# A change to a kernel

A Trainium2 kernel in raw Bass. Each change is traced through the code before it is run; then its result is given, and at the end why.

## The inputs

From the reference program:

~~~python
D_MODEL = 1024
BATCH = 1
SEQ = 256
DEPTH = 1
N_MEM = 256
MAX_POS_OFFSET = 1024
BLOCK = 128
RMS_EPS = 1e-6
NEG_INF = -1e30
MLA_HEADS = 8
MLA_NOPE = 64
MLA_ROPE = 32
MLA_V = 64
MLA_QK_DIM = MLA_NOPE + MLA_ROPE
MLA_Q_RANK = 384
MLA_KV_RANK = 256
ROPE_THETA = 10000.0
MLA_WIDTH = MLA_HEADS * MLA_V
DIL_PAIRS = ((128, 1), (512, 4), (2048, 16))
DIL_GROUPS = 3
DIL_HEADS_PER_GROUP = 4
DIL_HEADS = DIL_GROUPS * DIL_HEADS_PER_GROUP
DIL_HEAD_DIM = 128
DIL_WIDTH = DIL_HEADS_PER_GROUP * DIL_HEAD_DIM
MEM_HEADS = 4
MEM_HEAD_DIM = 128
MEM_WIDTH = MEM_HEADS * MEM_HEAD_DIM
N_BRANCH = 3
D_FF = 2816
CONV_WIDTH = 3
OFF_Q = MLA_Q_RANK
OFF_KV = OFF_Q + MLA_KV_RANK
OFF_KR = OFF_KV + MLA_ROPE
OFF_DIL = OFF_KR + 3 * DIL_HEADS * DIL_HEAD_DIM
OFF_MEMQ = OFF_DIL + MEM_WIDTH
D_IN = OFF_MEMQ + N_BRANCH * D_MODEL
DEPTH_2 = 2
D_RG = D_MODEL
RG_HEADS = 8
RG_HEAD_DIM = D_RG // RG_HEADS
D_ML = D_MODEL
ML_HEADS = 4
ML_HEAD_DIM = D_ML // ML_HEADS
D_MIX = D_RG + D_ML
def setup_inputs(seed=0):
    out = dict(first_inputs(seed))
    for name, value in second_inputs(seed + 1).items():
        if name != "x":
            out[name + "_2"] = value
    return out
def setup_inputs(seed=0):
    import zlib
    import numpy as np
    out = dict(_drawn_inputs(seed))
    spreads = {}
    factors = {'mla_q_norm': 2.956,
     'g_mem': 3.526,
     'conv_b': 6.75,
     'norm_g_2': 8.0,
     'b_ada_2': 4.279,
     'rg_conv_b_2': 55.853,
     'rg_w_a_2': 5.336,
     'rg_b_a_2': 64.0,
     'rg_w_x_2': 2.813,
     'rg_b_x_2': 64.0,
     'rg_lambda_2': 2.944,
     'ml_conv_b_2': 8.0,
     'ml_w_if_2': 8.0,
     'ml_norm_g_2': 8.0,
     'final_g_2': 8.349}
    for name, (base, spread) in spreads.items():
        noise = np.random.default_rng([zlib.crc32(name.encode()), seed]).standard_normal(out[name].shape)
        drawn = base * np.exp(spread * noise) if base else spread * noise
        out[name] = __import__('jax').numpy.asarray(drawn.astype(out[name].dtype))
    for name, factor in factors.items():
        out[name] = (out[name] * factor).astype(out[name].dtype)
    return out
~~~

## The kernel

This version passes the check below. Parts that the changes do not touch are left out, as marked.

~~~python
from contextlib import ExitStack, contextmanager
import concourse.bass as bass
import numpy as np
from concourse import mybir
F32 = mybir.dt.float32
F32R = mybir.dt.float32r
I32 = mybir.dt.int32
ACT = mybir.ActivationFunctionType
ALU = mybir.AluOpType
AX = mybir.AxisListType
P = 128
S = 256
D = 1024
KD = D // P
# ... lines 15 to 17 left out
SLOTS = 4
HM, NOPE, ROPE, VM = 8, 64, 32, 64
KQ, KKV = 3, 2
GROUPS, HD, DH = 3, 4, 128
# ... lines 22 to 24 left out
KF = FF // P
LAYERS = 2
HR = 8
HL = 4
# ... lines 29 to 35 stand in the diff
    U[_n] = _at
    _at += _c
LAYER0 = _at
for _n, _c in _LAYER:
    U[_n] = _at
    _at += _c
PER_LAYER = _at - LAYER0
NU = LAYER0 + LAYERS * PER_LAYER
def _owners():
    own = ["a"] * NU
    def put(first, what):
        own[first:first + len(what)] = list(what)
# ... lines 48 to 52 left out
    put(U["wo"], "." * 7 + "a")
    put(U["up"], "v" * 2 * KF)
# ... lines 55 to 61 stand in the diff
OWNER = _owners()
TAKEN = {e: [sum(o == e for o in OWNER[:n + 1]) for n in range(NU)] for e in "av"}
LAYER_A = TAKEN["a"][LAYER0 + PER_LAYER] - TAKEN["a"][LAYER0]
# ... lines 65 to 83 left out
JOBS_MLA, JOBS_DIL, JOBS_MEM = range(0, HM), range(HM, HM + HD), range(HM + HD, HM + 2 * HD)
def affine(need, limit):
    for d in {b - a for a, b in zip(need, need[1:])} | {0}:
        a = max(x - d * i for i, x in enumerate(need))
        if all(a + d * i <= y for i, y in enumerate(limit)):
            return a, d
    raise ValueError(f"no line between {need} and {limit}")
def program(nc, w_units, w_ada, x_in, mem_in, pos_in, c_in, par1_in, par2_in, out):
    ctx = ExitStack()
    with ctx:
# ... lines 94 to 104 left out
        ar_m = sb("ar_m", [P, 12, S])
# ... lines 106 to 108 left out
        causal_t = sb("causal_t", [P, 384])
        ident = sb("ident", [P, P])
        ones = sb("ones", [P, P])
# ... lines 112 to 116 left out
        small = sb("small", [P, 64])
        tiny = sb("tiny", [P, 24])
        psum = ctx.enter_context(nc.psum_tensor("psum", [P, 8, 512], F32))
        eps = tiny[:, 0:1]
# ... lines 121 to 126 left out
        def c2(name, j=0, n=1):
            at = C2[name][0]
            return par2[:, at + j:at + j + n]
        def flat(ap):
            return ap.rearrange("p a b -> p (a b)")
# ... lines 132 to 153 left out
        late = ar_g[:, 0:6, :]
        z_up = ar_p[:, 0:1024].rearrange("p (r n) -> p r n", r=4)
        u_rg = ar_d[:, 0:8, :]
        xc = ar_d[:, 8:16, :]
        xm = ar_d[:, 16:24, :]
        so = ar_d[:, 24:32, :]
# ... lines 160 to 166 stand in the diff
        v_tok = flat(xm).rearrange("p (s n) -> p s n", s=2)
        sq_ml = xc
        row = [ar_p[0:HL, 2048 + S * i:2048 + S * (i + 1)] for i in range(5)]
        neg_row = flat(ar_m[0:HL, 8:10, :])
        gate_tok = small[:, 0:16].rearrange("p (s g) -> p s g", s=2)
        c_col = small[:, 16:24].rearrange("p (s h) -> p s h", s=2)
        w_ml = ar_p[:, 0:768].rearrange("p (r n) -> p r n", r=2)
        sw_ml = ar_p[:, 768:1536].rearrange("p (r n) -> p r n", r=2)
        floor_ml = ar_p[:, 1536:1792]
        den_ml = ar_p[:, 1792:2048]
# ... lines 177 to 180 left out
        def bank(b):
            return psum[:, b, :]
        def half(b, m):
            return psum[:, b, m * S:(m + 1) * S]
# ... lines 185 to 205 left out
        hi_done, lo_done, unit_used = sem("hi_done"), sem("lo_done"), sem("unit_used")
        taken = {"a": sem("taken_act"), "v": sem("taken_dve")}
# ... lines 208 to 228 left out
        dve_step, act_step, pool_step = sem("dve_step"), sem("act_step"), sem("pool_step")
# ... lines 230 to 233 left out
            def link(self, ins):
                self.n += 1
                ins.then_inc(self.sem, 1)
                self.eng.wait_ge(self.sem, self.off + self.n)
# ... lines 238 to 244 left out
        def taken_at(eng, n, loops=(), limit=None):
            for e in "av":
# ... lines 247 to 259 left out
                else:
# ... lines 261 to 263 left out
                    most = [min(most[i + n1 * j] - delta * j for j in range(n0)) for i in range(n1)]
# ... lines 265 to 268 left out
                eng.wait_ge(taken[e], value)
        def ring_free(eng, n, loops, start):
            turns, step = loops[-1][2], loops[-1][1]
            for e in "av":
# ... lines 273 to 279 stand in the diff
                    value = loops[0][0] * (TAKEN[e][n + loops[0][1]] - TAKEN[e][n]) + value
                eng.wait_ge(taken[e], value)
        def unit_of(n, loops=()):
# ... lines 283 to 285 left out
        def landed(n, loops=()):
# ... lines 287 to 291 left out
        def _(sp):
# ... lines 293 to 304 left out
            def modulation(k, slot):
                sp.wait_ge(ada_used, k + (-2))
                sp.dma_start(ada[:, slot, :], w_ada[bass.ds(k, 1)].rearrange("a p n -> p (a n)"))\
                    .then_inc(ada_in[slot], 16)
# ... lines 309 to 359 left out
        def _(a):
# ... lines 361 to 373 left out
            def ahead(n, loops=()):
                if n + 3 not in FIRST_UNITS:
                    hi(n + 3, loops)
            def product(n, loops=()):
                wait(unit_used, unit_of(n + 1, loops))
# ... lines 379 to 552 left out
            def up_turn(i, turns, first, direct):
                loops = ((i, 4, turns),)
                for r in range(4):
# ... lines 556 to 562 left out
                    a.activation(z_up[:, r, :], half(n % 4, 0), ACT.Identity,
                                 bias=c1("conv_b", i * 4 + (4 * first + r)),
                                 scale=c1("conv_w", i * 4 + (4 * first + r + 2 * 2 * KF))).then_inc(z_init, 1)
                    if r % 2:
                        taken_at(a, n - 1, loops)
                        a.activation(z_up[:, r - 1, :], z_up[:, r - 1, :], ACT.Silu).then_inc(silu_done, 1)
                wait(prod_done, i + (first + 1))
# ... lines 570 to 580 left out
            a.wait_ge(unit_used, U["down"])
# ... lines 582 to 586 left out
            with a.Fori(0, LAYERS) as lay:
# ... lines 588 to 592 left out
                a.activation(t8[0], t8[0], ACT.Exp, scale=-1.0).then_inc(sp_exp, 1)
# ... lines 594 to 599 left out
                for j in range(KD):
                    wait(tn_done, lay * KD + (SPLIT_BEFORE[N_LAYER] + j + 1))
                    a.activation(act[:, 16 + j, 0, :], tn[:, j, :], ACT.Identity,
                                 bias=mod[:, bass.ds(lay * 24 + j, 1)]).then_inc(nh_done, 1)
# ... lines 604 to 610 stand in the diff
                                     half(n % 4, 0), ACT.Identity,
# ... lines 612 to 622 stand in the diff
                                     half(n % 4, 0), ACT.Copy)
                        a.activation(xc[:, bass.ds(i * 4 + r, 1), :].rearrange("p a n -> p (a n)"),
                                     half(n % 4, 0), ACT.Identity,
# ... lines 626 to 671 stand in the diff
                ins.then_inc(rg_tanh, 1)
                a.wait_ge(rg_tanh, lay + 1)
                for q in range(2):
# ... lines 675 to 680 left out
                    ins.then_inc(taken["a"], 1)
# ... lines 682 to 686 left out
                for q in range(2):
# ... lines 688 to 692 left out
                    for b in range(2):
# ... lines 694 to 734 stand in the diff
            norm_std(N_FINAL, KD)
        @block.vector
        def _(v):
            step = Step(v, dve_step)
# ... lines 739 to 744 left out
            def ahead(n, loops=()):
                if n + 3 not in FIRST_UNITS:
                    lo(n + 3, loops)
            def act_lo(slot, src, count=1):
                return v.tensor_tensor(act[:, slot:slot + count, 1, :], src,
                                       act[:, slot:slot + count, 0, :].bitcast(F32), ALU.subtract)
# ... lines 751 to 755 left out
            def norm_split(n, k, src, gain, dst, slot):
                norm_rstd(n)
                for j in range(k + 1):
# ... lines 759 to 761 left out
                    if j:
                        v.wait_ge(nh_done, SPLIT_BEFORE[n] + j)
                        act_lo(slot + j - 1, dst[:, j - 1:j, :]).then_inc(nl_done, 1)
            def norm_add(n, gain):
# ... lines 766 to 770 left out
                v.tensor_tensor(x[:], x[:], tn[:], ALU.add).then_inc(res_done, 1)
# ... lines 772 to 980 left out
            with v.Fori(0, LAYERS) as lay, step.turns(lay, LAYERS, LINKS):
# ... lines 982 to 989 left out
                v.scalar_tensor_tensor(out=gain2, in0=mod[:, bass.ds(at, KD)], scalar=1.0,
                                       in1=c2("norm_g", 0, KD), op0=ALU.add, op1=ALU.mult).then_inc(dve_step, 1)
# ... lines 992 to 999 left out
                v.reciprocal(rstd[:], std[:]).then_inc(rstd_done, 1)
                v.wait_ge(rstd_done, lay + (N_LAYER + 1))
                for j in range(KD + 1):
# ... lines 1003 to 1005 left out
                    if j:
                        v.wait_ge(nh_done, lay * KD + (SPLIT_BEFORE[N_LAYER] + j))
                        v.scalar_tensor_tensor(out=act[:, 16 + j - 1, 1, :], in0=tn[:, j - 1, :],
# ... lines 1009 to 1019 stand in the diff
                                at = i * 4 + (C2[w][0] + (3 - shift) * KD + r)
                                tile = dst[:, bass.ds(i * 4 + r, 1), shift:S].rearrange("p a n -> p (a n)")
                                ins = v.scalar_tensor_tensor(out=tile, in0=psum[:, n % 4, 0:S - shift],
                                                             scalar=par2[:, bass.ds(at, 1)], in1=tile,
                                                             op0=ALU.mult, op1=ALU.add)
                                if shift < 3:
# ... lines 1026 to 1050 stand in the diff
                    n = U["mlk"] + q
                    ahead(n, (L,))
                    v.wait_ge(unit_used, unit_of(n + 1, (L,)))
                    for b in range(2):
                        ins = v.tensor_copy(k_ml[:, 4 * q + 2 * b:4 * q + 2 * b + 2, :],
                                            bank(2 * q + b).rearrange("p (h t) -> p h t", h=2))
                    ins.then_inc(taken["v"], 1)
# ... lines 1058 to 1089 stand in the diff
                link(v.scalar_tensor_tensor(out=f, in0=f, scalar=0.0, in1=e, op0=ALU.min, op1=ALU.subtract))
                link(v.memset(t, 1.0))
                link(v.tensor_tensor_scan(q, t, f, 0.0, ALU.mult, ALU.add))
                link(v.tensor_tensor(li, li, q, ALU.subtract))
                link(v.tensor_tensor_scan(f, t, li, 0.0, ALU.mult, ALU.max))
# ... lines 1095 to 1148 stand in the diff
            v.wait_ge(std_done, N_FINAL + 1)
            v.reciprocal(rstd[:], std[:]).then_inc(rstd_done, 1)
# ... lines 1151 to 1155 left out
        def _(t):
            def mm3(out_ap, wh, wl, rh, rl, start, stop):
                t.matmul(out_ap, wh, rh, start=start, stop=False, skip_group_check=True)
                t.matmul(out_ap, wh, rl, start=False, stop=False, skip_group_check=True)
                return t.matmul(out_ap, wl, rh, start=False, stop=stop, skip_group_check=True)
            def unit(n, loops=(), limit=True):
                t.wait_ge(lo_done, unit_of(n + 1, loops))
            def wide(n, loops=()):
                r = n % SLOTS
                return (w_hi[:, r, :].rearrange("p (k m) -> p k m", k=8),
                        w_lo[:, r, :].rearrange("p (k m) -> p k m", k=8))
            def tile_product(n, slot, loops=()):
                unit(n, loops)
                wh, wl = wide(n)
                for k in range(KD):
                    ins = mm3(half(n % 4, 0), wh[:, k, :], wl[:, k, :], act[:, slot + k, 0, :],
                              act[:, slot + k, 1, :], k == 0, k == KD - 1)
                ins.then_inc(unit_used, 1)
            def value_pair(n, slot, loops=()):
                for u in range(2):
# ... lines 1176 to 1185 left out
                    ins.then_inc(unit_used, 1)
# ... lines 1187 to 1363 left out
            for b in range(3):
                for q in range(4):
# ... lines 1366 to 1374 left out
                    ins.then_inc(unit_used, 1)
# ... lines 1376 to 1387 left out
                      1, total=KF)
            norm_sum(N_FFN_OUT, sq, KD)
# ... lines 1390 to 1427 stand in the diff
                                  for w in (w_hi, w_lo))
                        for h in range(2):
                            for m in range(2):
                                for k in range(2):
                                    s = slot + 4 * u + 2 * h + k
                                    ins = mm3(half(first + 2 * u + h, m), wh[:, h, k, m * P:m * P + P],
# ... lines 1434 to 1513 stand in the diff
                    elif k >= 8 and k % 2 == 0:
                        t.wait_ge(yl_done, lay * 6 + (2 + (k - 8) // 2 + 1))
# ... lines 1516 to 1522 stand in the diff
def _tile_columns(w):
    k, n = w.shape
    return w.reshape(k // P, P, n // P, P).transpose(2, 1, 0, 3).reshape(n // P, P, k)
def _pack_units(i):
# ... lines 1527 to 1530 left out
    def put(a):
        units.append(np.ascontiguousarray(a, np.float32))
# ... lines 1533 to 1566 left out
    g, v = _tile_columns(up[:, :FF]), _tile_columns(up[:, FF:])
    put(np.stack([g, v], 1).reshape(2 * KF, P, UNIT))
# ... lines 1569 to 1580 stand in the diff
    return out
def _col(a):
    return np.ascontiguousarray(a.reshape(-1, P).T)
def _pack_params(i):
    par1 = np.zeros((P, NP1), np.float32)
    def put(par, cols, name, a):
        at, n = cols[name]
        assert a.shape == (P, n), (name, a.shape, n)
        par[:, at:at + n] = a
# ... lines 1590 to 1602 left out
    for lay in range(LAYERS):
# ... lines 1604 to 1635 left out
~~~

## The check

Each version is built for the chip and then run in the instruction-level simulator with its race detector on. The run must end, and the outputs must be finite and agree with the reference within bounds. A version can fail by a data race, a semaphore race, a deadlock, NaN or inf, wrong values, a read of memory that it has not written, or a refusal by the build. The simulator fills memory that was never written with NaN and refuses most reads of bytes that still belong to an earlier tile.

## Change 1, to the kernel above

~~~diff
--- before.py
+++ after.py
@@ -29,7 +29,7 @@
 RG_C = 8.0
 _ORDER = (("memk", 4), ("memv", 4), ("latent", 6), ("qk", 24), ("v", 12), ("uq", 4), ("ukvk", 1), ("ukvv", 1),
           ("memq", 4), ("gates", 24), ("branch", 12), ("wo", 8), ("up", 2 * KF), ("down", KF))
-_LAYER = (("in", 40), ("rg", 2), ("mlq", 2), ("mlk", 2), ("mlv", 2), ("out", 16))
+_LAYER = (("conv", 16), ("rg", 2), ("z", 8), ("mlq", 2), ("mlk", 2), ("mlv", 2), ("late", 16), ("out", 16))
 U = {}
 _at = 0
 for _n, _c in _ORDER:
@@ -55,7 +55,7 @@
     put(U["down"], "." * (KF - 1) + "a")
     for lay in range(LAYERS):
         o = lay * PER_LAYER
-        put(U["in"] + o, "v" * 16)
+        put(U["conv"] + o, "v" * 16)
         put(U["mlk"] + o, "v" * 2)
         put(U["out"] + o, "." * 16)
     return own
@@ -160,7 +160,8 @@
         zy = ar_g[:, 0:16, :]
         k_ml = ar_g[:, 16:24, :]
         q_ml = ar_m[:, 0:8, :]
-        rg_r = xc
+        rg_r = so
+        rg_sq = xc
         rg_t = ar_p[:, 0:2048].rearrange("p (a b) -> p a b", b=S)
         rg_i = (ar_m[:, 8:12, :], ar_d[:, 32:36, :])
         v_ml = u_rg
@@ -273,7 +274,13 @@
                 need = [TAKEN[e][n - 3 + step * i] for i in range(1, turns)]
                 if need[-1] <= TAKEN[e][start - 1]:
                     continue
-                a, d = affine(need, [TAKEN[e][n - 1 + step * i] for i in range(1, turns)])
+                most = [TAKEN[e][n - 1 + step * i] for i in range(1, turns)]
+                if turns == 2:
+                    need, most = [TAKEN[e][n - 3]] + need, [TAKEN[e][n - 1]] + most
+                    a, d = affine(need, most)
+                    a += d
+                else:
+                    a, d = affine(need, most)
                 assert 0 < a - d <= TAKEN[e][n - 1]
                 value = loops[-1][0] * d + (a - d)
                 if len(loops) == 2:
@@ -604,7 +611,7 @@
                 with a.Fori(0, 2) as i:
                     loops = (L, (i, 4, 2))
                     for r in range(4):
-                        n = U["in"] + r
+                        n = U["conv"] + r
                         ahead(n, loops)
                         product(n, loops)
                         a.activation(u_rg[:, bass.ds(i * 4 + r, 1), :].rearrange("p a n -> p (a n)"),
@@ -612,11 +619,15 @@
                                      bias=par2[:, bass.ds(i * 4 + (C2["rg_b"][0] + r), 1)],
                                      scale=par2[:, bass.ds(i * 4 + (C2["rg_w"][0] + 3 * KD + r), 1)])\
                             .then_inc(z_init, 1)
+                taken_at(a, U["conv"] + 7, (L,))
+                for h in range(2):
+                    a.activation(act[:, 8 + 4 * h:12 + 4 * h, 0, :], u_rg[:, 4 * h:4 * h + 4, :], ACT.Copy)\
+                        .then_inc(xs_hi, 1)
                 a.wait_ge(nl_done, lay * KD + SPLIT_BEFORE[N_LAYER + 1])
                 with a.Fori(0, 2) as i:
                     loops = (L, (i, 4, 2))
                     for r in range(4):
-                        n = U["in"] + 8 + r
+                        n = U["conv"] + 8 + r
                         ahead(n, loops)
                         product(n, loops)
                         a.activation(xm[:, bass.ds(i * 4 + r, 1), :].rearrange("p a n -> p (a n)"),
@@ -626,46 +637,34 @@
                                      bias=par2[:, bass.ds(i * 4 + (C2["ml_b"][0] + r), 1)],
                                      scale=par2[:, bass.ds(i * 4 + (C2["ml_w"][0] + 3 * KD + r), 1)])\
                             .then_inc(z_init, 1)
-                taken_at(a, U["in"] + 15, (L,))
+                ahead(U["rg"], (L,))
+                ahead(U["rg"] + 1, (L,))
+                product(U["rg"], (L,))
+                for h in range(HR):
+                    ins = a.activation(rg_i[h // 4][:, h % 4, :], half(h // 2, h % 2), ACT.Sigmoid, bias=c2("b_x", h))
+                ins.then_inc(taken["a"], 1)
+                product(U["rg"] + 1, (L,))
+                for h in range(HR):
+                    ins = a.activation(rg_r[:, h, :], half(4 + h // 2, h % 2), ACT.Sigmoid, bias=c2("b_a", h))
+                ins.then_inc(taken["a"], 1)
+                taken_at(a, U["conv"] + 15, (L,))
+                for h in range(2):
+                    a.activation(act[:, 4 * h:4 * h + 4, 0, :], xm[:, 4 * h:4 * h + 4, :], ACT.Copy)\
+                        .then_inc(xs_hi, 1)
                 a.activation(xc[:], xc[:], ACT.Silu).then_inc(xc_silu, 1)
+                a.wait_ge(xc_silu, lay + 1)
                 for h in range(2):
-                    a.activation(act[:, 8 + 4 * h:12 + 4 * h, 0, :], u_rg[:, 4 * h:4 * h + 4, :], ACT.Copy)\
+                    a.activation(act[:, 8 + 4 * h:12 + 4 * h, 0, :], xc[:, 4 * h:4 * h + 4, :], ACT.Copy)\
                         .then_inc(xs_hi, 1)
-                with a.Fori(0, 4) as i:
-                    loops = (L, (i, 4, 4))
+                with a.Fori(0, 2) as i:
+                    loops = (L, (i, 4, 2))
                     for r in range(4):
-                        n = U["in"] + 16 + r
+                        n = U["z"] + r
                         ahead(n, loops)
                         product(n, loops)
                         a.activation(zy[:, bass.ds(i * 4 + r, 1), :].rearrange("p a n -> p (a n)"),
                                      half(n % 4, 0), ACT.Silu).then_inc(taken["a"], 1)
-                for h in range(2):
-                    a.activation(act[:, 4 * h:4 * h + 4, 0, :], xm[:, 4 * h:4 * h + 4, :], ACT.Copy)\
-                        .then_inc(xs_hi, 1)
-                with a.Fori(0, 2) as i:
-                    loops = (L, (i, 4, 2))
-                    for r in range(4):
-                        n = U["in"] + 32 + r
-                        ahead(n, loops)
-                        product(n, loops)
-                        a.activation(so[:, bass.ds(i * 4 + r, 1), :].rearrange("p a n -> p (a n)"),
-                                     half(n % 4, 0), ACT.Sigmoid).then_inc(taken["a"], 1)
-                a.wait_ge(xc_silu, lay + 1)
-                for h in range(2):
-                    a.activation(act[:, 16 + 4 * h:20 + 4 * h, 0, :], xc[:, 4 * h:4 * h + 4, :], ACT.Copy)\
-                        .then_inc(xs_hi, 1)
-                ahead(U["rg"], (L,))
-                ahead(U["rg"] + 1, (L,))
-                product(U["rg"], (L,))
-                a.wait_ge(xs_lo, lay * 6 + 6)
-                for h in range(HR):
-                    ins = a.activation(rg_r[:, h, :], half(4 + h // 2, h % 2), ACT.Sigmoid, bias=c2("b_a", h))
-                ins.then_inc(taken["a"], 1)
-                product(U["rg"] + 1, (L,))
-                for h in range(HR):
-                    ins = a.activation(rg_i[h // 4][:, h % 4, :], half(h // 2, h % 2), ACT.Sigmoid, bias=c2("b_x", h))
-                ins.then_inc(taken["a"], 1)
-                a.wait_ge(taken["a"], lay * LAYER_A + (TAKEN["a"][U["rg"] + 1]))
+                a.wait_ge(taken["a"], lay * LAYER_A + TAKEN["a"][U["rg"] + 1])
                 a.wait_ge(sp_done, lay * 2 + 2)
                 for h in range(HR):
                     ins = a.activation(rg_t[:, h, :], rg_r[:, h, :], ACT.Tanh, scale=soft[:, h:h + 1])
@@ -694,41 +693,56 @@
                         ins = a.activation(v_ml[:, 4 * q + 2 * b:4 * q + 2 * b + 2, :],
                                            bank(4 + 2 * q + b).rearrange("p (h t) -> p h t", h=2), ACT.Copy)
                     ins.then_inc(taken["a"], 1)
+                def gate_tiles(*tiles):
+                    for m in tiles:
+                        n = U["late"] + m
+                        ahead(n, (L,))
+                        product(n, (L,))
+                        if m < KD:
+                            ins = a.activation(zy[:, KD + m, :], half(n % 4, 0), ACT.Silu)
+                        else:
+                            ins = a.activation(so[:, m - KD, :], half(n % 4, 0), ACT.Sigmoid)
+                        ins.then_inc(taken["a"], 1)
+                gate_tiles(0, 1)
                 a.wait_ge(rg_arg, lay * 2 + 2)
                 a.activation(rg_t[:], rg_t[:], ACT.Sqrt).then_inc(rg_sqrt, 1)
                 for q in range(4):
                     a.wait_ge(vt_ready, lay * 4 + (q + 1))
-                    a.activation(v_tok[:, q // 2, (q % 2) * 512:(q % 2 + 1) * 512], bank(q), ACT.Copy)\
+                    a.activation(v_tok[:, q // 2, (q % 2) * 512:(q % 2 + 1) * 512], bank(4 + q), ACT.Copy)\
                         .then_inc(vt_copied, 1)
+                gate_tiles(2, 3)
                 a.wait_ge(f_abs, lay + 1)
                 a.activation(row[2], row[2], ACT.Exp, scale=-1.0).then_inc(f_exp, 1)
+                gate_tiles(4, 5, 6, 7)
                 a.wait_ge(yr_done, lay * 5 + 1)
                 for h in range(2):
                     a.activation(act[:, 8 + 4 * h:12 + 4 * h, 0, :], zy[:, 4 * h:4 * h + 4, :], ACT.Copy)\
                         .then_inc(yh_done, 1)
                 for h in range(HL):
+                    gate_tiles(8 + 2 * h, 9 + 2 * h)
                     a.wait_ge(wm_ready, lay * HL + (h + 1))
                     a.activation(w_ml[:, h % 2, 0:256], w_ml[:, h % 2, 0:256], ACT.Exp, bias=c_col[:, 0, h:h + 1])
                     a.activation(w_ml[:, h % 2, 256:384], w_ml[:, h % 2, 256:384], ACT.Exp,
                                  bias=c_col[:, 1, h:h + 1]).then_inc(we_ready, 1)
                     if h:
                         a.wait_ge(cell_done, lay * HL + h)
-                    a.activation(floor_ml, half(2 + h % 2, 1), ACT.Exp).then_inc(floor_ready, 1)
+                    a.activation(floor_ml, half(5, 1), ACT.Exp).then_inc(floor_ready, 1)
                 for h in range(HL):
                     a.wait_ge(cell_done, lay * HL + (h + 1))
                     a.activation(sq_ml[:, 2 * h:2 * h + 2, :], so[:, 2 * h:2 * h + 2, :], ACT.Square)\
                         .then_inc(hsq_done, 1)
+                for m in range(3):
+                    ahead(U["out"] + m, (L,))
                 for h in range(HL):
                     a.wait_ge(hss_done, lay * HL + (h + 1))
-                    ins = a.activation(sq_ml[:, 2 * h, :], half(4 + h, 0), ACT.Sqrt, bias=eps, scale=1.0 / 256)
-                    ins.then_inc(hstd_done, 1)
-                for m in range(2):
-                    ahead(U["out"] + m, (L,))
+                    a.activation(sq_ml[:, 2 * h, :], half(4 + h, 0), ACT.Sqrt, bias=eps, scale=1.0 / 256)\
+                        .then_inc(hstd_done, 1)
                 for h in range(HL):
                     a.wait_ge(yr_done, lay * 5 + (h + 2))
                     a.activation(act[:, 2 * h:2 * h + 2, 0, :], zy[:, 8 + 2 * h:10 + 2 * h, :], ACT.Copy)\
                         .then_inc(yh_done, 1)
-                for m in range(2, 13):
+                    ahead(U["out"] + 3 + h, (L,))
+                for m in range(7, 13):
                     ahead(U["out"] + m, (L,))
             a.wait_ge(res_done, LAYERS + 2)
             norm_square(N_FINAL, x, sq, KD)
@@ -1009,11 +1023,17 @@
                                                scalar=mod[:, bass.ds(lay * 24 + (j - 1), 1)],
                                                in1=act[:, 16 + j - 1, 0, :].bitcast(F32), op0=ALU.add,
                                                op1=ALU.subtract).then_inc(nl_done, 1)
+                def split(which, slot, src):
+                    for h in range(2):
+                        v.wait_ge(xs_hi, lay * 6 + (2 * which + h + 1))
+                        act_lo(slot + 4 * h, src[:, 4 * h:4 * h + 4, :], 4).then_inc(xs_lo, 1)
                 for part, (dst, w) in enumerate(((u_rg, "rg_w"), (xc, "ml_w"))):
+                    if part:
+                        split(0, 8, u_rg)
                     with v.Fori(0, 2) as i, step.turns(i, 2, 8):
                         loops = (L, (i, 4, 2))
                         for r in range(4):
-                            n = U["in"] + 8 * part + r
+                            n = U["conv"] + 8 * part + r
                             ahead(n, loops)
                             v.wait_ge(z_init, lay * 16 + (i * 4 + (2 * KF + 8 * part + r + 1)))
                             for shift in (1, 2, 3):
@@ -1026,25 +1046,17 @@
                                     link(ins)
                                 else:
                                     ins.then_inc(taken["v"], 1)
-                def split(which, slot, src):
-                    for h in range(2):
-                        v.wait_ge(xs_hi, lay * 6 + (2 * which + h + 1))
-                        act_lo(slot + 4 * h, src[:, 4 * h:4 * h + 4, :], 4).then_inc(xs_lo, 1)
-                split(0, 8, u_rg)
-                with v.Fori(0, 4) as i:
-                    for r in range(4):
-                        ahead(U["in"] + 16 + r, (L, (i, 4, 4)))
-                split(1, 0, xm)
-                with v.Fori(0, 2) as i:
-                    for r in range(4):
-                        ahead(U["in"] + 32 + r, (L, (i, 4, 2)))
-                split(2, 16, xc)
                 ahead(U["rg"], (L,))
                 ahead(U["rg"] + 1, (L,))
-                v.wait_ge(taken["a"], lay * LAYER_A + TAKEN["a"][U["rg"] + 1])
+                split(1, 0, xm)
+                split(2, 8, xc)
+                v.wait_ge(taken["a"], lay * LAYER_A + TAKEN["a"][U["rg"]])
                 for h in range(2):
                     ins = v.tensor_tensor(rg_i[h], rg_i[h], u_rg[:, 4 * h:4 * h + 4, :], ALU.mult)
                 ins.then_inc(rg_arg, 1)
+                with v.Fori(0, 2) as i:
+                    for r in range(4):
+                        ahead(U["z"] + r, (L, (i, 4, 2)))
                 for q in range(2):
                     ahead(U["mlq"] + q, (L,))
                 for q in range(2):
@@ -1058,32 +1070,35 @@
                 for q in range(2):
                     ahead(U["mlv"] + q, (L,))
                 v.wait_ge(rg_exp, lay + 1)
-                link(v.tensor_tensor(xm[:], rg_r[:], rg_r[:], ALU.mult))
-                v.scalar_tensor_tensor(out=flat(rg_t), in0=flat(xm), scalar=1.0, in1=flat(rg_t), op0=ALU.add,
+                link(v.tensor_tensor(rg_sq[:], rg_r[:], rg_r[:], ALU.mult))
+                v.scalar_tensor_tensor(out=flat(rg_t), in0=flat(rg_sq), scalar=1.0, in1=flat(rg_t), op0=ALU.add,
                                        op1=ALU.mult).then_inc(rg_arg, 1)
+                for m in range(2):
+                    ahead(U["late"] + m, (L,))
+                v.wait_ge(gt_ready, lay + 1)
+                for blk in range(2):
+                    ins = v.tensor_tensor(gate_tok[:, blk, :], psum[:, 4, 8 * blk:8 * blk + 8], c2("b_if", 0, 8),
+                                          ALU.add)
+                ins.then_inc(gt_done, 1)
+                ahead(U["late"] + 2, (L,))
                 v.wait_ge(rg_sqrt, lay + 1)
                 for h in range(2):
                     ins = v.tensor_tensor(rg_i[h], rg_i[h], rg_t[:, 4 * h:4 * h + 4, :], ALU.mult)
                 link(ins)
+                v.wait_ge(gr_ready, lay + 1)
+                li, f, e, t, q = row
+                v.tensor_copy(li, psum[0:HL, 5, 0:S])
+                link(v.tensor_copy(f, psum[0:HL, 5, S:2 * S]))
+                v.scalar_tensor_tensor(out=e, in0=f, scalar=-1.0, in1=f, op0=ALU.mult, op1=ALU.max)\
+                    .then_inc(f_abs, 1)
+                ahead(U["late"] + 3, (L,))
                 for h in range(HR):
                     ins = v.tensor_tensor_scan(rg_t[:, h, :], rg_r[:, h, :], rg_i[h // 4][:, h % 4, :], 0.0,
                                                ALU.mult, ALU.add)
                 link(ins)
                 v.tensor_tensor(zy[:, 0:8, :], zy[:, 0:8, :], rg_t[:], ALU.mult).then_inc(yr_done, 1)
-                v.wait_ge(gt_ready, lay + 1)
-                for blk in range(2):
-                    ins = v.tensor_tensor(gate_tok[:, blk, :], psum[:, 6, 8 * blk:8 * blk + 8], c2("b_if", 0, 8),
-                                          ALU.add)
-                ins.then_inc(gt_done, 1)
-                v.wait_ge(gr_ready, lay + 1)
-                li, f, e, t, q = row
-                v.tensor_copy(li, psum[0:HL, 7, 0:S])
-                link(v.tensor_copy(f, psum[0:HL, 7, S:2 * S]))
-                v.scalar_tensor_tensor(out=e, in0=f, scalar=-1.0, in1=f, op0=ALU.mult, op1=ALU.max)\
-                    .then_inc(f_abs, 1)
-                for h in range(2):
-                    v.wait_ge(yh_done, lay * 6 + (h + 1))
-                    act_lo(8 + 4 * h, zy[:, 4 * h:4 * h + 4, :], 4).then_inc(yl_done, 1)
+                for m in (4, 5):
+                    ahead(U["late"] + m, (L,))
                 v.wait_ge(f_exp, lay + 1)
                 poly = neg_row[:, 0:S]
                 log1p(e, e, t, q, poly)
@@ -1095,54 +1110,64 @@
                 v.tensor_scalar(neg_row[:, 0:S], f, -1.0, None, ALU.mult)
                 v.scalar_tensor_tensor(out=neg_row[:, S:2 * S], in0=f, scalar=-1.0, in1=q, op0=ALU.mult,
                                        op1=ALU.subtract).then_inc(rows_done, 1)
+                for m in (6, 7):
+                    ahead(U["late"] + m, (L,))
                 v.wait_ge(cc_ready, lay + 1)
-                v.tensor_copy(small[:, 16:24], psum[:, 6, 0:8]).then_inc(cc_done, 1)
+                v.tensor_copy(small[:, 16:24], psum[:, 7, 0:8]).then_inc(cc_done, 1)
                 def decay(h):
                     v.wait_ge(mb_ready, lay * HL + (h + 1))
-                    v.tensor_tensor(w_ml[:, h % 2, 0:256], half(2 + h % 2, 0), causal_t[:, 0:256], ALU.add)
-                    v.tensor_tensor(w_ml[:, h % 2, 256:384], psum[:, 2 + h % 2, 128:256], causal_t[:, 256:384],
+                    v.tensor_tensor(w_ml[:, h % 2, 0:256], half(5, 0), causal_t[:, 0:256], ALU.add)
+                    v.tensor_tensor(w_ml[:, h % 2, 256:384], psum[:, 5, 128:256], causal_t[:, 256:384],
                                     ALU.add).then_inc(wm_ready, 1)
                 decay(0)
+                for h in range(2):
+                    v.wait_ge(yh_done, lay * 6 + (h + 1))
+                    act_lo(8 + 4 * h, zy[:, 4 * h:4 * h + 4, :], 4).then_inc(yl_done, 1)
                 for h in range(HL):
+                    ahead(U["late"] + 8 + 2 * h, (L,))
+                    ahead(U["late"] + 9 + 2 * h, (L,))
+                    v.wait_ge(st_ready, lay * HL + (h + 1))
+                    v.wait_ge(we_ready, lay * HL + (h + 1))
+                    v.scalar_tensor_tensor(out=sw_ml[:, h % 2, :], in0=psum[:, 4, 0:384], scalar=256 ** -0.5,
+                                           in1=w_ml[:, h % 2, :], op0=ALU.mult, op1=ALU.mult)\
+                        .then_inc(sw_ready, 1)
                     if h + 1 < HL:
                         decay(h + 1)
-                    v.wait_ge(st_ready, lay * HL + (h + 1))
-                    v.wait_ge(we_ready, lay * HL + (h + 1))
-                    v.scalar_tensor_tensor(out=sw_ml[:, h % 2, :], in0=psum[:, h % 2, 0:384], scalar=256 ** -0.5,
-                                           in1=w_ml[:, h % 2, :], op0=ALU.mult, op1=ALU.mult)\
-                        .then_inc(sw_ready, 1)
                     v.wait_ge(num_ready, lay * HL + (h + 1))
                     v.wait_ge(floor_ready, lay * HL + (h + 1))
-                    link(v.tensor_tensor(den_ml, half(6 + h % 2, 0), floor_ml, ALU.max))
-                    link(v.scalar_tensor_tensor(out=den_ml, in0=half(6 + h % 2, 0), scalar=-1.0,
+                    link(v.tensor_tensor(den_ml, half(7, 0), floor_ml, ALU.max))
+                    link(v.scalar_tensor_tensor(out=den_ml, in0=half(7, 0), scalar=-1.0,
                                                 in1=den_ml, op0=ALU.mult, op1=ALU.max))
                     link(v.reciprocal(den_ml, den_ml))
                     for dv in range(2):
-                        ins = v.tensor_tensor(ar_m[:, 10 + dv, :], half(4 + h % 2, dv), den_ml, ALU.mult)
+                        ins = v.tensor_tensor(ar_m[:, 10 + dv, :], half(6, dv), den_ml, ALU.mult)
                     link(ins)
+                    taken_at(v, U["late"] + 9 + 2 * h, (L,))
                     v.tensor_tensor(so[:, 2 * h:2 * h + 2, :], so[:, 2 * h:2 * h + 2, :], ar_m[:, 10:12, :],
                                     ALU.mult).then_inc(cell_done, 1)
+                for m in range(3):
+                    ahead(U["out"] + m, (L,))
                 v.wait_ge(cell_done, lay * HL + HL)
-                for h in range(HL):
-                    v.wait_ge(hstd_done, lay * HL + (h + 1))
-                    link(v.reciprocal(den_ml, sq_ml[:, 2 * h, :]))
-                    for dv in range(2):
-                        m = 2 * h + dv
-                        ins = v.scalar_tensor_tensor(out=so[:, m, :], in0=so[:, m, :], scalar=c2("head_g", m),
-                                                     in1=den_ml, op0=ALU.mult, op1=ALU.mult)
-                    link(ins)
-                    zh = zy[:, 8 + 2 * h:10 + 2 * h, :]
-                    v.tensor_tensor(zh, zh, so[:, 2 * h:2 * h + 2, :], ALU.mult).then_inc(yr_done, 1)
-                for m in range(2):
-                    ahead(U["out"] + m, (L,))
-                for h in range(HL):
-                    v.wait_ge(yh_done, lay * 6 + (h + 3))
-                    act_lo(2 * h, zy[:, 8 + 2 * h:10 + 2 * h, :], 2).then_inc(yl_done, 1)
-                for m in range(2, 13):
+                for h in range(HL + 1):
+                    if h < HL:
+                        v.wait_ge(hstd_done, lay * HL + (h + 1))
+                        link(v.reciprocal(den_ml, sq_ml[:, 2 * h, :]))
+                        for dv in range(2):
+                            m = 2 * h + dv
+                            ins = v.scalar_tensor_tensor(out=so[:, m, :], in0=so[:, m, :], scalar=c2("head_g", m),
+                                                         in1=den_ml, op0=ALU.mult, op1=ALU.mult)
+                        link(ins)
+                        zh = zy[:, 8 + 2 * h:10 + 2 * h, :]
+                        v.tensor_tensor(zh, zh, so[:, 2 * h:2 * h + 2, :], ALU.mult).then_inc(yr_done, 1)
+                    if h:
+                        v.wait_ge(yh_done, lay * 6 + (h + 2))
+                        act_lo(2 * h - 2, zy[:, 6 + 2 * h:8 + 2 * h, :], 2).then_inc(yl_done, 1)
+                        ahead(U["out"] + 2 + h, (L,))
+                for m in range(7, 13):
                     ahead(U["out"] + m, (L,))
                 v.wait_ge(unit_used, unit_of(U["out"] + 16, (L,)))
                 for m in range(KD):
-                    ins = v.scalar_tensor_tensor(out=x[:, m, :], in0=half(4 + m // 2, m % 2),
+                    ins = v.scalar_tensor_tensor(out=x[:, m, :], in0=half(m // 2, m % 2),
                                                  scalar=mod[:, bass.ds(lay * 24 + (16 + m), 1)], in1=x[:, m, :],
                                                  op0=ALU.mult, op1=ALU.add)
                 ins.then_inc(res_done, 1)
@@ -1390,38 +1415,38 @@
             with t.Fori(0, LAYERS) as lay:
                 L = (lay, PER_LAYER, LAYERS)
                 norm_sum(N_LAYER, sq, KD, lay + N_LAYER)
-                for first, turns in ((0, 4), (16, 6)):
+                for name, turns in (("conv", 4), ("z", 2)):
+                    if name == "z":
+                        for u in range(2):
+                            n = U["rg"] + u
+                            unit(n, (L,))
+                            if u == 0:
+                                t.wait_ge(xs_lo, lay * 6 + 2)
+                                taken_at(t, U["conv"] + 15, (L,))
+                            wh, wl = wide(n)
+                            for h in range(HR):
+                                ins = mm3(half(4 * u + h // 2, h % 2), wh[:, h, :], wl[:, h, :],
+                                          act[:, 8 + h, 0, :], act[:, 8 + h, 1, :], True, True)
+                            ins.then_inc(unit_used, 1)
                     with t.Fori(0, turns) as i:
                         loops = (L, (i, 4, turns))
                         for r in range(4):
-                            n = U["in"] + first + r
-                            if r == 0 and first:
-                                taken_at(t, U["in"] + first - 1, (L,))
+                            n = U[name] + r
+                            if r == 0 and name == "z":
+                                taken_at(t, U["rg"], (L,))
                             elif r == 0:
                                 t.wait_ge(nl_done, lay * KD + SPLIT_BEFORE[N_LAYER + 1])
-                            ring_free(t, n, loops, U["in"] + first)
+                            ring_free(t, n, loops, U[name])
                             tile_product(n, 16, loops)
-                for u in range(2):
-                    n = U["rg"] + u
-                    unit(n, (L,))
-                    if u == 0:
-                        t.wait_ge(xs_lo, lay * 6 + 2)
-                    else:
-                        taken_at(t, U["in"] + 39, (L,))
-                    wh, wl = wide(n)
-                    for h in range(HR):
-                        ins = mm3(half((4 if u == 0 else 0) + h // 2, h % 2), wh[:, h, :], wl[:, h, :],
-                                  act[:, 8 + h, 0, :], act[:, 8 + h, 1, :], True, True)
-                    ins.then_inc(unit_used, 1)
-                for name, slot, first in (("mlq", 16, 4), ("mlk", 16, 0), ("mlv", 0, 4)):
+                for name, slot, first in (("mlq", 8, 4), ("mlk", 8, 0), ("mlv", 0, 4)):
                     for u in range(2):
                         n = U[name] + u
                         unit(n, (L,))
                         if name == "mlq":
-                            taken_at(t, U["rg"], (L,))
+                            taken_at(t, U["rg"] + 1, (L,))
                             t.wait_ge(xs_lo, lay * 6 + 6)
                         elif name == "mlk":
-                            taken_at(t, U["rg"] + 1, (L,))
+                            taken_at(t, U["z"] + 7, (L,))
                         else:
                             taken_at(t, U["mlq"] + u, (L,))
                         wh, wl = (w[:, n % SLOTS, :].rearrange("p (h k m) -> p h k m", h=2, k=2)
@@ -1434,80 +1459,92 @@
                                               wl[:, h, k, m * P:m * P + P], act[:, s, 0, :], act[:, s, 1, :],
                                               k == 0, k == 1)
                         ins.then_inc(unit_used, 1)
+                def gate_tiles(*tiles):
+                    for m in tiles:
+                        n = U["late"] + m
+                        taken_at(t, n - 3, (L,))
+                        tile_product(n, 16, (L,))
+                gate_tiles(0, 1)
                 taken_at(t, U["mlv"] + 1, (L,))
                 for q in range(4):
                     for c in range(4):
-                        ins = t.transpose(psum[:, q, c * P:c * P + P],
+                        ins = t.transpose(psum[:, 4 + q, c * P:c * P + P],
                                           v_ml[:, 4 * (q % 2) + c, (q // 2) * P:(q // 2) * P + P], ident[:])
                     ins.then_inc(vt_ready, 1)
+                t.wait_ge(vt_copied, lay * 4 + 1)
                 for blk in range(2):
                     for c in range(24):
                         src = (q_ml, k_ml, v_ml)[c // 8]
-                        ins = t.matmul(psum[:, 6, 8 * blk:8 * blk + 8], src[:, c % 8, blk * P:blk * P + P],
+                        ins = t.matmul(psum[:, 4, 8 * blk:8 * blk + 8], src[:, c % 8, blk * P:blk * P + P],
                                        c2("w_if", 8 * c, 8), start=c == 0, stop=c == 23, skip_group_check=True)
                 ins.then_inc(gt_ready, 1)
+                gate_tiles(2)
+                t.wait_ge(vt_copied, lay * 4 + 2)
+                t.wait_ge(gt_done, lay + 1)
+                for blk in range(2):
+                    for part in range(2):
+                        ins = t.transpose(psum[0:HL, 5, part * S + blk * P:part * S + blk * P + P],
+                                          gate_tok[:, blk, 4 * part:4 * part + 4], ident[:])
+                ins.then_inc(gr_ready, 1)
                 def ml_scores(h):
-                    if h == 0:
-                        t.wait_ge(vt_copied, lay * 4 + 4)
-                    if h >= 2:
-                        t.wait_ge(sw_ready, lay * HL + (h - 1))
+                    if h:
+                        t.wait_ge(sw_ready, lay * HL + h)
                     for k in range(2):
                         m = 2 * h + k
-                        t.matmul(psum[:, h % 2, 0:256], k_ml[:, m, 0:128], q_ml[:, m, :], start=k == 0,
+                        t.matmul(psum[:, 4, 0:256], k_ml[:, m, 0:128], q_ml[:, m, :], start=k == 0,
                                  stop=False, skip_group_check=True)
                     for k in range(2):
                         m = 2 * h + k
-                        ins = t.matmul(psum[:, h % 2, 256:384], k_ml[:, m, 128:256], q_ml[:, m, 128:256],
+                        ins = t.matmul(psum[:, 4, 256:384], k_ml[:, m, 128:256], q_ml[:, m, 128:256],
                                        start=False, stop=k == 1, skip_group_check=True)
                     ins.then_inc(st_ready, 1)
+                def spread(h):
+                    if h:
+                        t.wait_ge(floor_ready, lay * HL + h)
+                    t.matmul(bank(5), ident[0:HL, h:h + 1].to_broadcast([HL, P]), neg_row, start=True,
+                             stop=True).then_inc(mb_ready, 1)
                 ml_scores(0)
-                ml_scores(1)
-                t.wait_ge(gt_done, lay + 1)
-                for blk in range(2):
-                    for part in range(2):
-                        ins = t.transpose(psum[0:HL, 7, part * S + blk * P:part * S + blk * P + P],
-                                          gate_tok[:, blk, 4 * part:4 * part + 4], ident[:])
-                ins.then_inc(gr_ready, 1)
+                gate_tiles(3, 4, 5, 6, 7)
+                t.wait_ge(vt_copied, lay * 4 + 4)
                 t.wait_ge(rows_done, lay + 1)
                 for blk in range(2):
-                    ins = t.matmul(psum[:, 6, 4 * blk:4 * blk + 4], row[0][:, blk * P:blk * P + P],
+                    ins = t.matmul(psum[:, 7, 4 * blk:4 * blk + 4], row[0][:, blk * P:blk * P + P],
                                    ident[0:HL, 0:HL], start=True, stop=True, skip_group_check=True)
                 ins.then_inc(cc_ready, 1)
-                def spread(h):
-                    if h >= 2:
-                        t.wait_ge(floor_ready, lay * HL + (h - 1))
-                    t.matmul(bank(2 + h % 2), ident[0:HL, h:h + 1].to_broadcast([HL, P]), neg_row, start=True,
-                             stop=True).then_inc(mb_ready, 1)
                 spread(0)
-                t.wait_ge(cc_done, lay + 1)
                 for h in range(HL):
+                    gate_tiles(8 + 2 * h, 9 + 2 * h)
                     if h + 1 < HL:
                         spread(h + 1)
-                    if h + 1 < HL and h >= 1:
-                        ml_scores(h + 1)
                     t.wait_ge(sw_ready, lay * HL + (h + 1))
-                    if h >= 2:
-                        t.wait_ge(cell_done, lay * HL + (h - 1))
+                    if h:
+                        t.wait_ge(cell_done, lay * HL + h)
+                    else:
+                        t.wait_ge(cc_done, lay + 1)
                     sw = sw_ml[:, h % 2, :]
                     for dv in range(2):
                         c = 256 * h + 128 * dv
-                        t.matmul(half(4 + h % 2, dv), v_tok[:, 0, c:c + P], sw[:, 0:256], start=dv == 0, stop=False,
+                        t.matmul(half(6, dv), v_tok[:, 0, c:c + P], sw[:, 0:256], start=dv == 0, stop=False,
                                  skip_group_check=True)
-                        t.matmul(psum[:, 4 + h % 2, dv * S + 128:dv * S + 256], v_tok[:, 1, c:c + P],
+                        t.matmul(psum[:, 6, dv * S + 128:dv * S + 256], v_tok[:, 1, c:c + P],
                                  sw[:, 256:384], start=False, stop=True, skip_group_check=True)
-                    t.matmul(psum[:, 6 + h % 2, 0:256], ones[:], sw[:, 0:256], start=True, stop=False,
+                    t.matmul(psum[:, 7, 0:256], ones[:], sw[:, 0:256], start=True, stop=False,
                              skip_group_check=True)
-                    t.matmul(psum[:, 6 + h % 2, 128:256], ones[:], sw[:, 256:384], start=False, stop=True,
+                    t.matmul(psum[:, 7, 128:256], ones[:], sw[:, 256:384], start=False, stop=True,
                              skip_group_check=True).then_inc(num_ready, 1)
-                t.wait_ge(cell_done, lay * HL + HL)
-                for h in range(HL):
-                    t.wait_ge(hsq_done, lay * HL + (h + 1))
-                    for k in range(2):
-                        ins = t.matmul(half(4 + h, 0), ones[:], sq_ml[:, 2 * h + k, :], start=k == 0, stop=k == 1)
-                    ins.then_inc(hss_done, 1)
-                t.wait_ge(hstd_done, lay * HL + HL)
+                    if h + 1 < HL:
+                        ml_scores(h + 1)
                 for k in range(16):
                     n = U["out"] + k
+                    if k == 0:
+                        taken_at(t, U["late"] + 15, (L,))
+                    if k == 2:
+                        for h in range(HL):
+                            t.wait_ge(hsq_done, lay * HL + (h + 1))
+                            for kk in range(2):
+                                ins = t.matmul(half(4 + h, 0), ones[:], sq_ml[:, 2 * h + kk, :], start=kk == 0,
+                                               stop=kk == 1)
+                            ins.then_inc(hss_done, 1)
                     unit(n, (L,))
                     if k in (0, 4):
                         t.wait_ge(yl_done, lay * 6 + (k // 4 + 1))
@@ -1516,7 +1553,7 @@
                     slot = (k + 8) % 16
                     wh, wl = wide(n)
                     for m in range(KD):
-                        ins = mm3(half(4 + m // 2, m % 2), wh[:, m, :], wl[:, m, :], act[:, slot, 0, :],
+                        ins = mm3(half(m // 2, m % 2), wh[:, m, :], wl[:, m, :], act[:, slot, 0, :],
                                   act[:, slot, 1, :], k == 0 and m % 2 == 0, k == 15)
                     ins.then_inc(unit_used, 1)
             norm_sum(N_FINAL, sq, KD)
@@ -1569,12 +1606,16 @@
     put(i["w_ffn_down"][0].reshape(KF, P, D))
     for lay in range(LAYERS):
         w = i["w_in_2"][lay]
-        for a in (0, 2, 1, 4, 3):
-            put(_tile_columns(w[:, a * D:(a + 1) * D]))
-        for name in ("rg_w_a_2", "rg_w_x_2"):
+        def inputs_of(*parts):
+            for part in parts:
+                put(_tile_columns(w[:, part * D:(part + 1) * D]))
+        inputs_of(0, 2)
+        for name in ("rg_w_x_2", "rg_w_a_2"):
             put(i[name][lay].transpose(1, 0, 2).reshape(1, P, UNIT))
+        inputs_of(1)
         for name in ("ml_w_q_2", "ml_w_k_2", "ml_w_v_2"):
             put(i[name][lay].reshape(2, 2, 2, P, 256).transpose(0, 3, 1, 2, 4).reshape(2, P, UNIT))
+        inputs_of(4, 3)
         put(i["w_out_2"][lay].reshape(16, P, D))
     out = np.concatenate(units)
     assert out.shape == (NU, P, UNIT), out.shape
~~~

### Trace

1. Hunks in order.
- `_LAYER`: in/rg/… becomes conv 16, rg 2, z 8, mlq, mlk, mlv, late 16, out 16.
- `_owners`: DVE owns conv.
- `rg_r = so`, new `rg_sq = xc`.
- `ring_free`: a case for `turns == 2`.
- ACT: xs copies moved, rg before z, `gate_tiles` on banks 0-3, v copies from banks 4-7, floor from bank 5, hstd and yh reordered.
- DVE: splits moved, gate reads from banks 4, 5 and 7, cell single-buffered on banks 4-7, merged final loop, residual from banks 0-3.
- PE: the matching order; the sums of squares move inside the `out` loop at k == 2.
- `_pack_units`: parts 0, 2, rg x, rg a, 1, q/k/v, 4, 3, out.

2. Unit numbers. The sum of `_ORDER` is 170, so conv 170, rg 186, z 188, mlq 196, mlk 198, mlv 200, late 202, out 218, end 234. The layer is 64 units as before. ACT takes 2+8+2+2+16 = 30 per layer, as before. Packing: late 0-7 is part 4, written to `zy[:, KD + m]`, as the old units 24-31 were; late 8-15 is part 3, for `so`. rg unit 0 is now `rg_w_x_2`, read with `b_x` from banks 0-3. All agree.

3. `ring_free` for z, with A = TAKEN a[185]. n=188: need [A, A+4], most [A+2, A+6]. d=4 gives a=A; `a += d` makes `a - d` = A. Turn 0 waits A, turn 1 waits A+4, and z+0 is A+3. n=191: need A+3, most A+5. Turn 0 is also covered by `taken_at(t, U["rg"], (L,))`, which frees banks 0-3. Closed.

4. Does `act[8:16]` lose u_rg too early? ACT writes the xc copy there after `product(U["rg"] + 1)`, so both rg products have finished reading. xs_hi runs u_rg 1-2, xm 3-4, xc 5-6, and the DVE splits 0, 1, 2 wait exactly those. mlq reads slot 8 after `xs_lo` 6. Slots 16-23 stay untouched until late 15. Closed.

5. `rg_r = so`: the scans read it, then `yr_done` is raised. ACT waits `yr_done, lay * 5 + 1` before `gate_tiles(8 + 2 * h, ...)` first writes `so`. `rg_sq = xc` is written after `rg_exp`; the ACT copies of xc precede that. `neg_row` overlays rg_i[0], and `log1p` follows the scans on DVE. `v_tok` over xm is written after vt_ready, downstream of xs_lo 6. Closed.

6. Late tiles. Late 0 uses bank 2 and waits unit 199, mlk+1, the last reader of bank 2. Late 2 uses bank 0 and waits 201. Late 4 (bank 2) waits 203, past late 0. Transposes use banks 4-7 after mlv+1. The gate matmul enters bank 4 after vt_copied 1; the row transposes enter bank 5 after vt_copied 2 and gt_done; scores enter bank 4 after gt_done.

7. Deadlock? Late 3-7 need lo halves made by DVE `ahead` of late 0-4. Ahead late 3 follows f_abs, which needs gr_ready, issued by PE before late 3. ACT gates 4-7 need f_abs only. DVE ahead late 7 needs late 6 used; late 6's lo came from ahead late 3. In the cell loop, trip h=1 needs late 11, made by ahead late 8 in trip 0; trip 3 needs 14 and 15, made in trip 2. No cycle.

8. Ahead counts. ACT `out`: 0-2, 3-6, 7-12. DVE: 0-2, `2 + h` for h=1..4 giving 3-6, then 7-12. `ahead(U["out"] + 2)` needs out+1 used. PE runs k=0 and 1 on late 15 and yl_done 1 alone, so ACT gets through and then serves hss. The DVE `yh_done, lay * 6 + (h + 2)` is 3 at h=1, with `zy[:, 8:10]`. Closed.

9. Cell, trips 0 and 1. `sw_ready` h frees bank 4. Floor h frees bank 5 before `spread(h + 1)`, and decay h preceded floor h through wm_ready. PE waits `cell_done, lay * HL + h` before the num matmuls overwrite banks 6 and 7; trip 0 waits cc_done. At h=3, PE waits cell_done 3, fills banks 6 and 7 and raises num_ready 4. DVE then computes den from bank 7, and only afterwards reads `half(6, dv)`; cell_done 4 comes last.

10. Sums of squares. The old code had `t.wait_ge(cell_done, lay * HL + HL)` first; that line is removed. The new code at k == 2:
`t.wait_ge(hsq_done, lay * HL + (h + 1))`, then a matmul into `half(4 + h, 0)`.
Which reads of banks 4-7 does that wait cover?
- h=0, bank 4: last read is sw of head 3; PE already waited sw_ready 4.
- h=1, bank 5: last read is floor 3, ahead of all squares on ACT, whose queue the Trainium skill (PSUM page) calls strict FIFO; Square 1 carries the increment. Covered.
- h=2, bank 6: the wait is hsq_done 3. ACT raises 3 after `a.wait_ge(cell_done, lay * HL + (h + 1))` with h=2, that is cell_done 3. Head 3's reads of `half(6, 0)` end only before cell_done 4. Not covered.
- h=3, bank 7: hsq_done 4 follows cell_done 4. Covered.

11. Does another wait order bank 6? Between num_ready 4 and this matmul, PE waits: late 15 taken (an ACT sigmoid; the DVE count there ends at mlk), `unit(out+0)`, yl_done 1, `unit(out+1)`. lo(out+1) comes from DVE `ahead(U["late"] + 14)`, at the head of trip h=3, before the reads. lo(out+2) also comes from there, and `unit(n)` for k=2 stands after the sums anyway. hsq_done 1-3 trace to cell_done 1-3. ACT's Square 2 needs no head-3 cell result. No edge leads from the DVE read of `half(6, 0)` for head 3 to the PE write.

12. Is it masked by time? k=0 and k=1 put 48 matmuls in between, against a handful of DVE ops, so the values are likely right in practice. This is duration, not an edge. The read and write share the same bytes of bank 6, and the Trainium skill (PSUM) says a PE write meeting a VectorE read in one bank × quadrant is an error, to be guarded by semaphore. A detector that credits a waiter with every increment already arrived could see hsq_done at 4 and stay silent; the printed lines do not settle that.

13. Rest. The `out` group on banks 0-3 starts after late 15 is taken; the residual reads them after all 16 units are used. The hstd reads on banks 4-7 precede yh, yl and the next layer. No value, index or space fault was found.

14. Weighing: numbering, packing, slots and progress all close. One access is unordered: head 2's sum of squares into bank 6 against DVE's head-3 cell read, left by the dropped cell_done wait. It occurs in each layer. The forecast is a data race on PSUM bank 6, with some chance that the long matmul gap hides it.

Verdict before the run: it fails with a data race (chance of passing: 27 in 100).

### Result

The version failed with a data race.

~~~text
PsumBankConflict: PSUM bank conflict (core 0): PE WRITE(psum) and the earlier DVE READ(psum) both use PSUM bank 6, partitions 0-31, and nothing orders them: the earlier instruction is DVE instruction #845 and engine PE is only synchronized with DVE instructions through #840.
Prior Instruction I-4541 : DVE TensorTensor out=[dt.float32@ar_m_set+2816:[[3072, 128], [1, 256]]] in=[dt.float32@psum_set+3328:[[4096, 128], [1, 256]], dt.float32@ar_p_set+1792:[[3456, 128], [1, 256]]] op=AluOpType.mult  update:S[dve_step]++1
Current Instruction I-8538 :  PE Matmult wait:S[hsq_done]>=R[PE_tmp_8383] out=[dt.float32@psum_set+3072:[[4096, 128], [1, 256]]] in=[dt.float32@ar_d_set+3072:[[9216, 128], [1, 256]], dt.float32@ones_set:[[128, 128], [1, 128]]] start_tensor_calc=True stop_tensor_calc=False tile_size=(128, 128) tile_position=(0, 0) 
~~~

## Trying a fix

Step 10 found it: I-8538 writes bank 6 at 3072, head 2's sum waiting `hsq_done` 3; I-4541 reads `half(6, 1)` at 3328, head 3's DVE #845. PE's #840 fits head 3's `sw_ready`. The sums need `cell_done` 4; banks 4, 5 and 7 are covered.

~~~diff
--- before.py
+++ after.py
@@ -1540,4 +1540,5 @@
                         taken_at(t, U["late"] + 15, (L,))
                     if k == 2:
+                        t.wait_ge(cell_done, lay * HL + HL)
                         for h in range(HL):
                             t.wait_ge(hsq_done, lay * HL + (h + 1))
~~~

`cell_done` 4 follows both head-3 reads of bank 6, so no sum can precede them. DVE reaches that increment without needing any `out` unit used, and `out` units 0 and 1 still run first, so no cycle arises. The next layer's increments follow this wait through `num_ready`. The remaining risk is a later fault that the stop hid, in the `out` loop or the second layer; the traced orders there close. Chance of passing: 88 in 100.

The patched version passed the check.

The run confirms that the added wait orders bank 6, and no second fault failed the check; the patched version was not run on a chip. It cures the race and leaves the single-buffered cell in place. It gives up the overlap of the sums for heads 0 and 1 with head 3's cell. By the trace, waiting only before head 2's sum would do, since head 3's already has `hsq_done` 4; that form was not run. The bodies of `hi` and `lo` are left out, so the try's claim that no cycle arises rests on the run, which ended. The `ring_free` hunk was not tested alone.

## Why change 1 failed

Two engines that use one PSUM bank and quadrant need an ordering between them, even in disjoint columns: that is the rule of the message and of the Trainium skill's PSUM page.

Before the change, `t.wait_ge(cell_done, lay * HL + HL)` stood before the sums, and head 3's products lay in bank 5 because of `half(4 + h % 2, dv)`. Restored at k == 2, the wait is enough, since `link(ins)` waits for DVE's reads before cell_done 4 can rise.

On a chip an overlap would raise PSUM_COLLISION, but 48 matmuls at k=0 and 1 come between and may hide it; not run.

The trace in hindsight. The forecast was right. Steps 10 and 11 decided it, and they hold.

Step 12, "share the same bytes of bank 6", holds for the read of `half(6, 0)` that step 11 names; the reported read of `half(6, 1)` starts at the column where the 256-column write ends. Step 7, "trip 3 needs 14 and 15, made in trip 2", is false: late 14 comes from `ahead` of late 11 in trip 1, only late 15 from trip 2. Its "ACT gates 4-7 need f_abs only" leaves out the unit_used wait of `product`. Step 8, "on late 15 and yl_done 1 alone", leaves out the lo_done waits of `unit`, which step 11 lists.

The result settles step 12's doubt: the detector did not credit an hsq_done 4 that the wait had not asked for.

To carry over. When PSUM banks are reassigned or a wait is dropped, check for each later access which use of that bank and quadrant by another engine came last, and whether a remaining wait orders the access after that use. A per-head wait covers a later head's accesses only if they, or a wait for them, come before the counted increment on the engine that raises it.
